# A change to a kernel

A Trainium2 kernel in Tile. Each change is traced through the code before it is run; then its result is given, and at the end why.

## The inputs

From the reference program:

~~~python
D_MODEL = 1024
BATCH = 1
SEQ = 1024
DEPTH = 1
DEC_BATCH = 8
DEC_SEQ = 8
PAST_LEN = 8192
PAGE_SIZE = 128
PLE_DIM = 256
D_FF = 2816
NORM_EPS = 1e-6
GDN_HEADS = 4
GDN_DK = 128
GDN_DV = 128
GDN_CONV = 4
GDN_CHUNK = 64
SWA_HEADS = 8
SWA_KV_HEADS = 2
SWA_HD = 64
WINDOW = 128
ROT_DIM = SWA_HD // 4
ROPE_THETA = 500000.0
GDN_QK_W = GDN_HEADS * GDN_DK
GDN_V_W = GDN_HEADS * GDN_DV
GDN_CONV_W = 2 * GDN_QK_W + GDN_V_W
SWA_Q_W = SWA_HEADS * SWA_HD
SWA_KV_W = SWA_KV_HEADS * SWA_HD
MIX_W = GDN_V_W + SWA_Q_W
IN_SIZES = (GDN_CONV_W, GDN_V_W, GDN_HEADS, GDN_HEADS, SWA_Q_W, SWA_KV_W, SWA_KV_W)
IN_W = sum(IN_SIZES)
kernel_name = 'hymba_gdn_swa_macaron_decode_step'
_first_inputs = setup_inputs
_narrow_inputs = setup_inputs
~~~

The reference program's inputs, by name, type and shape:

~~~text
x_prompt: float32 [1, 1024, 1024]
x_sample: float32 [8, 8, 1024]
state_gdn: float32 [1, 8, 4, 128, 128]
state_conv: float32 [1, 8, 3, 1536]
cache_swa_k: float32 [1, 8, 128, 2, 64]
cache_swa_v: float32 [1, 8, 128, 2, 64]
p_prompt: float32 [1, 1, 1024, 256]
p_sample: float32 [1, 8, 8, 256]
norm_ffn1: float32 [1, 1024]
ffn1_gu: float32 [1, 1024, 5632]
ffn1_down: float32 [1, 2816, 1024]
norm_mix: float32 [1, 1024]
w_in: float32 [1, 1024, 2824]
conv_w: float32 [1, 4, 1536]
a_log: float32 [1, 4]
dt_bias: float32 [1, 4]
gdn_norm: float32 [1, 128]
sinks: float32 [1, 8]
w_out: float32 [1, 1024, 1024]
norm_ffn2: float32 [1, 1024]
ffn2_gu: float32 [1, 1024, 5632]
ffn2_down: float32 [1, 2816, 1024]
norm_ple: float32 [1, 1024]
ple_proj: float32 [1, 256, 1024]
ple_gate: float32 [1, 1024, 1024]
norm_final: float32 [1024]
~~~

## The kernel

This version passes the check below. Parts that the changes do not touch are left out, as marked.

~~~python
from contextlib import ExitStack
import numpy as np
import concourse.bass as bass
import concourse.tile as tile
from concourse import mybir
from concourse._compat import with_exitstack
F32 = mybir.dt.float32
F32R = mybir.dt.float32r
I32 = mybir.dt.int32
AF = mybir.ActivationFunctionType
ALU = mybir.AluOpType
AX = mybir.AxisListType
PSUM = bass.MemoryType.PSUM
DRAM = bass.MemoryType.DRAM
P = 128
D = 1024
KD = D // P
SEQ = 1024
DB = 8
DT = 8
NS = DB * DT
NT = SEQ + NS
DFF = 2816
NF = DFF // P
NCH = 9
WIN = 128
PLE = 256
EPS = 1e-6
QW = NT // 4
HW = NT // 2
CH = [(i * QW, QW) for i in range(4)]
# ... lines 32 to 34 left out
BL = 32
G_F1, G_MIX, G_F2, G_PLE, G_FIN, G_GDN, G_CONV = 0, 8, 16, 24, 32, 40, 41
# ... lines 37 to 40 left out
CHAIN = ("so", "lv", "lvs", "pre", "go", "out", "qs")
OPT = dict(m=2, a=1, c=1, g=2, t=2, pkk0=1, pkk1=2, pdc0=0, pdc1=0, plv00=0, plv01=1, plv10=0, plv11=2, plv20=0, plv21=1, plv30=0,
# ... lines 43 to 45 left out
def _tables():
# ... lines 47 to 60 left out
    for half in range(2):
        new = np.where((kb == half * 4 + rb) & (kt <= rt), 0.0, NEG)
        items.append((f"dec{half}", np.concatenate([old, new], axis=1)))
    cols, off, at = [], {}, 0
# ... lines 65 to 80 left out
    return np.eye(P, dtype=np.float32), np.concatenate(cols, axis=1), off, rope, lower
def _lay_in(i):
    def columns(m):
        return m.reshape(NT, -1, P).transpose(2, 1, 0)
    def units(w):
# ... lines 86 to 91 left out
    wo = i["w_out"][0]
    wo = np.concatenate([wo[:512], wo[512:].reshape(2, 4, 64, D).transpose(1, 0, 2, 3).reshape(512, D)])
# ... lines 94 to 97 left out
    out = dict(
        x=columns(np.concatenate([i["x_prompt"][0], i["x_sample"].reshape(NS, D)])),
        p=columns(np.concatenate([i["p_prompt"][0, 0], i["p_sample"][0].reshape(NS, PLE)])),
        gu1=units(i["ffn1_gu"][0]), gu2=units(i["ffn2_gu"][0]),
        dn1=i["ffn1_down"][0].reshape(NF, P, D), dn2=i["ffn2_down"][0].reshape(NF, P, D),
# ... lines 103 to 128 left out
def decoder_layer(ctx: ExitStack, tc: tile.TileContext, mix_off, a, o):
    nc = tc.nc
    V, S, T, G = nc.vector, nc.scalar, nc.tensor, nc.gpsimd
    dr = ctx.enter_context(tc.tile_pool(name="dr", bufs=1, space=DRAM))
    def pool(st, name, bufs, side="left", space=None):
        kw = dict(space=space) if space is not None else dict(side=side)
        return st.enter_context(tc.tile_pool(name=name, bufs=bufs, reuse_waits="tile", **kw))
    cst = pool(ctx, "cst", 1)
    wr = pool(ctx, "wr", 4)
    wh = pool(ctx, "wh", 2)
    hs = pool(ctx, "hs", 3)
    xs = pool(ctx, "xs", 1)
    ident = cst.tile([P, P], F32, name="ident")
    ones_r = cst.tile([P, P], F32R, name="ones")
    ones = ones_r.bitcast(F32)
    vecs = cst.tile([P, NVEC], F32, name="vecs")
    gates, filled, fill = [], [0], [False]
    def mm(out, lhsT, rhs, start=True, stop=True):
        i = T.matmul(out, lhsT=lhsT, rhs=rhs, start=start, stop=stop)
        if fill[0] and OPT["q"]:
            at = filled[0] // OPT["q"]
            if at < len(gates):
                tc.add_manual_dep(i.ins, gates[at], NOSYNC, reason="fills the time up to the next step of the state")
                filled[0] += 1
        return i
# ... lines 154 to 159 left out
        V.tensor_scalar(out=y.bitcast(I32), in0=v.bitcast(I32), scalar1=-0.5, scalar2=float(0x5F3759DF),
                        op0=ALU.mult, op1=ALU.add)
        for _ in range(3):
# ... lines 163 to 166 left out
    def split(hi, lo, src, eng=V):
        S.copy(hi, src)
        eng.tensor_tensor(out=lo, in0=src, in1=hi.bitcast(F32), op=ALU.subtract)
    def raw_unit(src, cols=1024):
        raw = wr.tile([P, 1024], F32, tag="raw", name="raw")[:, :cols]
        nc.sync.dma_start(out=raw, in_=src)
        return raw
    def unit(src, eng=V):
        raw = raw_unit(src)
        w = wh.tile([P, 2, 1024], F32R, tag="t", name="t")
        split(w[:, 0], w[:, 1], raw, eng)
        return w[:, 0], w[:, 1]
    def acc3(ps, parts):
        n = len(parts)
        for idx, (whi, wlo, xhi, xlo) in enumerate(parts):
            mm(ps, whi, xhi, start=idx == 0, stop=False)
            mm(ps, whi, xlo, start=False, stop=False)
            mm(ps, wlo, xhi, start=False, stop=idx == n - 1)
    def blocks(w, n=KD):
        return [(w[0][:, k * P : (k + 1) * P], w[1][:, k * P : (k + 1) * P]) for k in range(n)]
    nc.scalar.dma_start(out=vecs, in_=a["vecs"])
    nc.scalar.dma_start(out=ident, in_=a["ident"])
    V.tensor_scalar(out=ones_r, in0=ident, scalar1=0.0, scalar2=1.0, op0=ALU.mult, op1=ALU.add)
    def slot(p, tag, shape, dtype=F32, name="s"):
        return p.tile([P] + shape, dtype, tag=tag, name=name)
    class Norm:
        def __init__(self, h, gcol):
            self.rows, self.gcol = h, gcol
            self.parts, self.acc = {}, [xs.tile([P, HW], F32, tag=f"r{c}", name=f"r{c}") for c in range(2)]
        def row(self, c, k, tp):
            src = self.rows[:, k, c * HW : (c + 1) * HW]
            g = vecs[:, self.gcol + k : self.gcol + k + 1]
            x = self.parts[c, k] = slot(xs, f"{'ab'[c]}{k}", [2, HW], F32R, "xn")
            S.activation(out=x[:, 0], in_=src, func=AF.Copy, scale=g)
            V.scalar_tensor_tensor(out=x[:, 1], in0=src, scalar=g, in1=x[:, 0].bitcast(F32), op0=ALU.mult, op1=ALU.subtract)
            if k == 0:
                S.activation(out=self.acc[c], in_=src, func=AF.Square)
            else:
# ... lines 205 to 230 stand in the diff
                                    scalar1=1.0 / D, scalar2=EPS, op0=ALU.mult, op1=ALU.add)
            r = rsqrt(cst, v, [P, nt], "nr")
# ... lines 233 to 259 stand in the diff
        wp = pool(up, tag + "w", 1, "right")
        tp = pool(up, tag + "t", 2, "right")
        ps = pool(up, tag + "ps", 8, space=PSUM)
        X, H = {}, {}
        PLACES = ([(xs, f"a{k}") for k in range(8)] + [(ys, f"y{k}") for k in range(6)],
                  [(ys, f"y{k}") for k in range(6, 14)] + [(xs, f"b{k}") for k in range(6)])
        def operands(c):
            if c == 0:
                hq = [[slot(ys, f"y{6 + 2 * i + j}", [KH, QW], name="hq") for j in range(2)] for i in range(2)]
            else:
                hq = [wh.tile([P, KD, QW], F32, tag="t", name="hq") for _ in range(2)]
                hq = [[h[:, :KH], h[:, KH:]] for h in hq]
            H[c] = hq
            for i in range(2):
                t0 = (2 * c + i) * QW
                for j in range(2):
                    for k in range(0, KH, 2 if c == 0 and i == 0 and not before else KH):
                        n = 2 if c == 0 and i == 0 and not before else KH
                        nc.sync.dma_start(out=hq[i][j][:, k : k + n], in_=src[:, j * KH + k : j * KH + k + n, t0 : t0 + QW])
            yield
            acc = tp.tile([P, HW], F32, tag="acc", name="acc", bufs=1)
            for i, eng in enumerate((G, V)):
# ... lines 282 to 293 stand in the diff
            places = dict(zip([(o, q) for o in ("B11", "B21", "B22", "T1", "T2", "T4", "T3") for q in range(2)], PLACES[c]))
            x = X[c] = {}
            def parts(o, src, eng=V):
                x[o] = tuple(slot(*places[o, q], [KH, QW], F32R, "hl"[q] + o) for q in range(2))
                split(*x[o], src, eng)
            for i in range(2):
                for j in range(2):
# ... lines 301 to 306 stand in the diff
                        parts("B22", hq[i][j], G)
                    yield
            (b11, b21), (b12, b22) = hq
# ... lines 310 to 344 stand in the diff
                I[c]["act"] = hs.tile([P, HW], F32, tag="row", name="act")
                I[c]["o0"], I[c]["o1"] = I[c]["act"][:, :QW], I[c]["act"][:, QW:]
            def product(i, *then):
                for c in cs2:
                    pt_ = ps.tile([P, 512], F32, tag="m", name="p" + WOPS[i])[:, :QW]
                    (wh_, wl), (xh, xl) = w[WOPS[i]], X[c][OPS[i]]
                    acc3(pt_, [(wh_[:, j * P : (j + 1) * P], wl[:, j * P : (j + 1) * P], xh[:, j], xl[:, j]) for j in range(KH)])
                    for out, x in then:
                        if x is None:
# ... lines 354 to 359 stand in the diff
                S.activation(out=I[c]["s0"], in_=I[c]["s0"], func=AF.Silu)
            product(2, ("u2", "p1"))
            product(3, ("u3", "u2"))
            product(4, ("o0", "u3"))
            for c in cs2:
                G.tensor_tensor(out=I[c]["o0"], in0=I[c]["s0"], in1=I[c]["o0"], op=ALU.mult)
            product(5, ("u3", "u3"), ("u2", "u2"))
            product(6, ("s1", "u2"))
            for c in cs2:
# ... lines 369 to 387 stand in the diff
                    g, x = vecs[:, gcol + k : gcol + k + 1], H[0][i][k // KH][:, k % KH]
                    hi, lo = (plain[k][:, q, i * QW : (i + 1) * QW] for q in range(2))
                    S.activation(out=hi, in_=x, func=AF.Copy, scale=g)
                    V.scalar_tensor_tensor(out=lo, in0=x, scalar=g, in1=hi.bitcast(F32), op0=ALU.mult, op1=ALU.subtract)
            def plain_product(w, i, name):
                pp_ = ps.tile([P, 512], F32, tag="m", name=name)[:, :QW]
                s = slice(i * QW, (i + 1) * QW)
                acc3(pp_, [w[k] + (plain[k][:, 0, s], plain[k][:, 1, s]) for k in range(KD)])
                return pp_
            def finish(f, i, act, pg_, pu):
                r, tg, tu = H["r", 0][:, i * QW : (i + 1) * QW], temp("p1"), temp("u2")
                V.tensor_tensor(out=tg, in0=pg_, in1=r, op=ALU.mult)
                S.activation(out=tg, in_=tg, func=AF.Silu)
                V.tensor_tensor(out=tu, in0=pu, in1=r, op=ALU.mult)
                G.tensor_tensor(out=act[:, i * QW : (i + 1) * QW], in0=tu, in1=tg, op=ALU.mult)
# ... lines 403 to 413 stand in the diff
            next(steps)
# ... lines 415 to 472 stand in the diff
                            xh, xl = (x[:, j, i * QW : (i + 1) * QW] for j in range(2))
# ... lines 474 to 481 stand in the diff
                        V.scalar_tensor_tensor(out=hm, in0=pd[m][i], scalar=0.5, in1=hm, op0=ALU.mult, op1=ALU.add)
                    end(c, q * KH + m)
        return st, end
    w_in = a["w_in"]
    scrH, scrO = (dr.tile([P, KD, NT], F32, name=n) for n in ("scrH", "scrO"))
    scrT = dr.tile([8, P, NT], F32, name="scrT")
    scrK = dr.tile([NT, 2, 512], F32, name="scrK")
# ... lines 489 to 492 left out
    scrD = dr.tile([NCH, P, 4, P], F32, name="scrD")
    scrY = dr.tile([NCH, P, 4, P], F32, name="scrY")
    scrZ = dr.tile([4, P, NT], F32, name="scrZ")
    scrQ = dr.tile([4, P, SEQ], F32, name="scrQ")
    scrG = dr.tile([8, P, NT], F32, name="scrG")
    def after(gcol, store=None):
        def start(h1, ps, fp, ys):
            nm = Norm(h1, gcol)
            def row(c, k):
# ... lines 502 to 513 stand in the diff
    pps = pool(ppst, "pps", OPT["m"], space=PSUM)
    pa = pool(ppst, "ppa", OPT["a"], space=PSUM)
    pc_ = pool(ppst, "ppc", OPT["c"], space=PSUM)
    pg = pool(ppst, "ppg", OPT["g"], space=PSUM)
    pw = pt = pool(ppst, "ppt", OPT["t"], space=PSUM)
# ... lines 519 to 521 left out
    pp = pool(rtop, "pp", 2, "right")
    mp = pool(rtop, "mp", 1, "right")
    def B(i, shape, name, dtype=F32):
        return big.tile([P] + shape, dtype, tag=f"b{i}", name=name)
    ctile = mp.tile([P, a["mixc"].shape[1]], F32, name="ctile")
    nc.sync.dma_start(out=ctile, in_=a["mixc"])
    def C(name):
        at, n = mix_off[name]
        return ctile[:, at : at + n]
    lmask = mp.tile([P, P + NS], F32R, name="lmask")
    lraw = B(12, [P + NS], "lraw")
    nc.sync.dma_start(out=lraw, in_=a["lower"])
    G.tensor_copy(lmask, lraw)
    ksT = mp.tile([P, NT], F32, name="ksT")
    vtok = mp.tile([P, NCH, P], F32, name="vtok")
    cs = {n: mp.tile([P, NCH, 4], F32, name="cs" + n) for n in ("sA", "nk", "kd", "egcn", "egc", "egl", "eq", "g")}
    gp = mp.tile([P, 2, NCH, 4], F32R, name="gp")
    eglS = mp.tile([P, DB, 4], F32, name="eglS")
    cvt_ = B(13, [12, 51], "cvt")
    cvs, cvo = cvt_[:, :, :24], cvt_[:, :, 24:]
    qd = mp.tile([P, DB, 4, DT], F32, name="qd")
    ss = mp.tile([P, NCH, 8], F32, name="ss")
    ab = mp.tile([P, NCH, 8], F32, name="ab")
    nc.scalar.dma_start(out=cvs, in_=a["sconv"])
    V.memset(ss, 1.0)
    V.memset(ab, 0.0)
    def proj_ps(ci, early):
# ... lines 549 to 585 stand in the diff
        G.memset(pre[:, 0:3], 0.0)
        G.tensor_copy(pre_s[:, :, 0:3], cvs[:, m].rearrange("p (b j) -> p b j", j=3))
        def ev_pre(pm, c0, wd, r):
            n = min(wd, SEQ - c0)
            V.tensor_tensor(out=pre[:, 3 + c0 : 3 + c0 + n], in0=pm[:, :n], in1=r[:, :n], op=ALU.mult)
# ... lines 591 to 597 stand in the diff
            wj = vecs[:, G_CONV + 12 * j + m : G_CONV + 12 * j + m + 1]
            for dst, src in ((cv[:, :SEQ], pre[:, j : j + SEQ]), (cv_s, pre_s[:, :, j : j + DT])):
                if j == 0:
                    S.activation(out=dst, in_=src, func=AF.Copy, scale=wj)
                else:
                    V.scalar_tensor_tensor(out=dst, in0=src, scalar=wj, in1=dst, op0=ALU.mult, op1=ALU.add)
# ... lines 604 to 610 stand in the diff
        if m >= 4:
            tok = B((14, 15)[m % 2], [8, P], "tok")
            tokS = B(16, [P], "tokS")[:NS]
        for t0 in range(0, NCH, 4):
            nt = min(4, NCH - t0)
            n = P if t0 < 8 else NS
            ptk = pt.tile([P, 4, P], F32, tag="t", name="ptk")
            for q in range(nt):
                T.transpose(ptk[:n, q], cv[:, (t0 + q) * P : (t0 + q) * P + n], ident)
            if m < 8:
                for q in range(nt):
                    junk = pp.tile([P, P], F32, tag="junk", name="junk", bufs=1)
                    S.activation(out=junk[:n], in_=ptk[:n, q], func=AF.Square, accum_out=ss[:n, t0 + q, m : m + 1])
            if m >= 4:
                if t0 < 8:
                    S.copy(tok[:, t0 : t0 + 4], ptk)
# ... lines 627 to 633 left out
        V.tensor_tensor(out=out, in0=x, in1=y, op=op)
    def scalars():
        tmp = B(12, [14, NCH, 4], "ctmp")
        x, t, s, s2, q, beta, sk, sV = (tmp[:, i] for i in range(8))
        tt(x, ab[:, :, 0:4], bc(vecs[:, G_DT : G_DT + 4], 1, NCH), ALU.add)
        V.scalar_tensor_tensor(out=t, in0=x, scalar=-1.0, in1=x, op0=ALU.mult, op1=ALU.max)
        S.activation(out=t, in_=t, func=AF.Exp, scale=-1.0)
        V.tensor_scalar(out=s, in0=t, scalar1=2.0, scalar2=None, op0=ALU.add)
# ... lines 642 to 644 left out
        V.tensor_scalar(out=q, in0=s2, scalar1=1.0 / 19.0, scalar2=None, op0=ALU.mult)
        for d in (17, 15, 13, 11, 9, 7, 5, 3):
            V.scalar_tensor_tensor(out=q, in0=q, scalar=1.0 / d, in1=s2, op0=ALU.add, op1=ALU.mult)
        V.scalar_tensor_tensor(out=q, in0=q, scalar=1.0, in1=s, op0=ALU.add, op1=ALU.mult)
        V.tensor_scalar(out=x, in0=x, scalar1=0.0, scalar2=None, op0=ALU.max)
        V.scalar_tensor_tensor(out=x, in0=q, scalar=2.0, in1=x, op0=ALU.mult, op1=ALU.add)
# ... lines 651 to 653 left out
        V.scalar_tensor_tensor(out=g, in0=x, scalar=-1.0, in1=bc(ea, 1, NCH), op0=ALU.mult, op1=ALU.mult)
        split(gp[:, 0], gp[:, 1], g)
        S.activation(out=beta, in_=ab[:, :, 4:8], func=AF.Exp, scale=-1.0)
        V.tensor_scalar(out=beta, in0=beta, scalar1=1.0, scalar2=None, op0=ALU.add)
        V.reciprocal(beta, beta)
        V.tensor_scalar(out=sk, in0=ss[:, :, 4:8], scalar1=EPS, scalar2=None, op0=ALU.add)
# ... lines 660 to 677 left out
        for dst, at in ((cs["egc"], 0), (cs["kd"], 64)):
# ... lines 679 to 684 left out
        V.tensor_scalar(out=cs["egcn"], in0=cs["egc"], scalar1=-1.0, scalar2=None, op0=ALU.mult)
    def q_scalars():
        V.tensor_scalar(out=cs["eq"], in0=ss[:, :, 0:4], scalar1=EPS, scalar2=128.0 * EPS, op0=ALU.add, op1=ALU.mult)
    def ntok(c):
        return P if c < 8 else NS
    def gps(name, w=P, key=None):
        at = OPT[key or name]
        return (pg, pa, pc_, pt, pps)[at].tile([P, 4, P], F32, tag="gactm"[at], name=name)[:, :, :w]
    def stage1(c):
        n, t0 = ntok(c), c * P
# ... lines 695 to 705 left out
        V.tensor_tensor(out=dec, in0=dec, in1=bc(Uc, 1, 4), op=ALU.mult)
# ... lines 707 to 739 left out
        V.tensor_tensor(out=t.rearrange("p h (b r) -> p h b r", b=nb), in0=bc(xc, 2, nb),
                        in1=bc(bc(m, 1, 4), 3, n // nb), op=ALU.mult)
    def load_x(t, c):
        n, src, q0, bl = (P, scrX, 4 * c, BL) if c < 8 else (NS, scrXs, 0, DT)
# ... lines 744 to 747 left out
    def levels(cs2, b0):
# ... lines 749 to 767 left out
        for b in (32, 64):
# ... lines 769 to 786 left out
            else:
                for j in R2:
                    pE, _ = bank(j, b)
# ... lines 790 to 798 left out
    def prep(s, c):
        n, t0 = ntok(c), c * P
# ... lines 801 to 822 left out
        return dict(c=c, n=n, t0=t0, v=v_, q=qk[:, :4], k=qk[:, 4:], qW=qk, XT=XT, KQ=KQ, kd=kd, vw=vw, oo=X[:n, 0], ot=Y[:, 0, :, :n])
    St = [None]
    stt = []
    def chain(I):
# ... lines 827 to 830 left out
        S1 = stt[0][:, c % 2]
# ... lines 832 to 867 left out
    def outp(I, alone=False):
# ... lines 869 to 880 left out
        V.scalar_tensor_tensor(out=mo, in0=mo, scalar=1.0 / P, in1=cs["eq"][:n, c], op0=ALU.mult, op1=ALU.add)
        ro = rsqrt(pp, mo, [n, 4], "ro")
        V.tensor_tensor(out=oo, in0=oo, in1=bc(ro, 2, P), op=ALU.mult)
        px = gps("pxg", n)
# ... lines 885 to 889 left out
    def sample_a(I, hh, slot):
# ... lines 891 to 893 left out
        pb = gps("pb").rearrange("p h q -> p (h q)")[:, : 2 * NS].rearrange("p (b w t) -> p b w t", w=2, t=DT)
# ... lines 895 to 898 left out
        G.tensor_tensor(out=S0, in0=S0, in1=bc(eglS[:, :, hh], 2, P), op=ALU.mult)
# ... lines 900 to 908 left out
        V.tensor_tensor(out=vm, in0=bc(I["vw"][:, hh], 1, DB), in1=bc(C("bm8")[:NS], 2, P), op=ALU.mult)
# ... lines 910 to 920 left out
        rot = pp.tile([P, NT], F32, tag="cv", name="rot")
# ... lines 922 to 925 left out
        G.tensor_tensor(out=rot, in0=rot, in1=trig[1], op=ALU.mult)
        V.tensor_tensor(out=x, in0=x, in1=trig[0], op=ALU.mult)
        V.tensor_tensor(out=dst, in0=x, in1=rot, op=ALU.add)
    def swa_k(w):
        xk = pp.tile([P, NT], F32, tag="pre", name="xk")
# ... lines 931 to 933 left out
    def swa_v(w):
        xv = pp.tile([P, NT], F32, tag="pre", name="xv")
        proj(w, plain(xv))
        for t0 in range(0, NCH, 4):
            nt = min(4, NCH - t0)
# ... lines 939 to 947 left out
        xq = pp.tile([P, NT], F32, tag="pre", name="xq")
# ... lines 949 to 952 left out
    def small(name, shape):
        return pp.tile([P] + shape, F32, tag=name, name=name)
    def softmax_out(e, mx, den, skc):
        V.tensor_tensor(out=e, in0=skc, in1=mx, op=ALU.subtract)
        S.activation(out=e, in_=e, func=AF.Exp)
        V.tensor_tensor(out=e, in0=e, in1=den, op=ALU.add)
# ... lines 959 to 980 left out
        V.tensor_scalar(out=nmx, in0=mx, scalar1=-1.0, scalar2=None, op0=ALU.mult)
# ... lines 982 to 986 left out
    def swa_b(g, u, sk, sc, pT, lo, mx, den, e, late):
# ... lines 988 to 992 left out
        for q in range(2):
            k0 = lo[q] // P
            px = bank("px", [2, 2, P], "px")
# ... lines 996 to 1008 left out
        V.tensor_tensor(out=os.rearrange("p q (k d) -> p q k d", k=2), in0=po, in1=bc(rd, 3, 64), op=ALU.mult)
        px = bank("pxo", [2, P], "pxo")
# ... lines 1011 to 1015 left out
    def swa(g, u, slot):
        wait.append(swa_a(g, u, slot))
        if len(wait) > 1:
            swa_b(*wait.pop(0))
    def swa_end():
        while wait:
            swa_b(*wait.pop(0))
# ... lines 1023 to 1031 left out
    def swa_sample(half, slot):
# ... lines 1033 to 1047 left out
        V.tensor_scalar(out=nmx, in0=mx, scalar1=-1.0, scalar2=None, op0=ALU.mult)
# ... lines 1049 to 1051 left out
        px = pw.tile([P, 2, 2, P], F32, tag="t", name="pxd")
# ... lines 1053 to 1065 left out
        V.tensor_tensor(out=os, in0=po, in1=bc(rd, 2, 64), op=ALU.mult)
# ... lines 1067 to 1072 left out
    def z_tile(m, w):
        cv = pp.tile([P, NT], F32, tag="cv", name="cvz")
        proj(w, plain(cv))
        S.activation(out=cv, in_=cv, func=AF.Silu)
        nc.scalar.dma_start(out=scrZ[m], in_=cv)
    def mix_split(k, late):
        c0, c1 = (HW, NT) if late else (0, HW)
        gt = pp.tile([P, NT], F32, tag="pre", name="gt")[:, c0:c1]
        nc.sync.dma_start(out=gt, in_=scrG[k, :, c0:c1])
        if k < 4:
            zt = pp.tile([P, NT], F32, tag="cv", name="zt")[:, c0:c1]
            nc.sync.dma_start(out=zt, in_=scrZ[k, :, c0:c1])
            (G if OPT["zp"] else V).tensor_tensor(out=gt, in0=gt, in1=zt, op=ALU.mult)
        x = oh[late, k] = slot(xs, f"{'ab'[late]}{k}", [2, HW], F32R, "oh")
        split(x[:, 0], x[:, 1], gt)
    def out_half(m, w, late, ps):
        w = blocks(w)
        row = hs.tile([P, HW], F32, tag="row", name="row")
        c0 = HW * late
        nc.sync.dma_start(out=row, in_=scrH[:, m, c0 : c0 + HW])
        for i in range(2):
            po = ps.tile([P, 512], F32, tag="m", name="pf")[:, :QW]
            s = slice(i * QW, (i + 1) * QW)
            fill[0] = True
            acc3(po, [w[k] + tuple(oh[late, k][:, j, s] for j in range(2)) for k in range(KD)])
            fill[0] = False
# ... lines 1099 to 1105 stand in the diff
    def go(c):
        chain(I[c])
    def out(c):
        outp(I[c], c == 0)
    def pre(i, c):
        I[c] = prep(i, c)
# ... lines 1112 to 1118 stand in the diff
            swa_q(m - 16, w)
        elif m == 20:
            trig = load_rope()
            swa_k(w)
        else:
            swa_v(w)
# ... lines 1125 to 1134 left out
    ops = dict(co=lambda m: conv_out(m, cvt[m]), sc=scalars, qs=q_scalars, s1=stage1, so=solve,
               lv=lambda i, b: levels((2 * i, 2 * i + 1), b), lvs=levels_sample, pre=lambda c, b: pre(b, c), go=go, out=out,
               end=end_state, cvo=conv_state, swa=swa, swe=swa_end, swl=swa_load, sws=swa_sample, sa=sam_a, sb=sam_b,
               so8=sam_out, ml=mix_split)
    first_tile = next(x[1] for x in ORDER if x[0] == "T")
    todo = [x for x in ORDER if x[0] in ("T", "wo")]
    rows_done = [x[1] for x in todo if x[0] == "wo"]
    todo += [("wf", m) for m in rows_done[:-2]]
    tiles = [x[1] for x in todo if x[0] == "T"]
    def weight(x):
        with tc.high_priority(OPT["hw"]) if OPT["hw"] else ExitStack():
            return unit((w_in if x[0] == "T" else a["w_out"])[x[1]], eng=G if OPT["wp"] and x[0] == "T" else V)
    ws = [weight(x) for x in todo[:2]]
    todo = todo[2:]
# ... lines 1149 to 1161 stand in the diff
                kept.append((x[0], w))
            else:
                next_weight()
        else:
            ahead = OPT["hc"] if op in CHAIN else OPT["hs"]
            with tc.high_priority(ahead) if ahead else ExitStack():
                ops[op](*x)
    for m in rows_done[:-2]:
        kept.append((m, None))
    def late_row(m, w):
        def go(ps):
            out_half(m, w or ws.pop(0), 1, ps)
            next_weight()
        return go
# ... lines 1176 to 1182 stand in the diff
    for k in range(kp):
        raw = slot(ys, f"y{k}", [NT], name="praw")
        nc.sync.dma_start(out=raw, in_=a["p"][:, k])
        for c in range(2):
            x = px[c, k] = slot(ys, f"y{2 + 2 * k + c}", [2, HW], F32R, "px")
            split(x[:, 0], x[:, 1], raw[:, c * HW : (c + 1) * HW], G)
    qws = []
    for j, i in enumerate((0, 4)):
        raw = wr.tile([P, 4, PLE], F32, tag="raw", name="qraw")
        nc.sync.dma_start(out=raw, in_=a["proj"][i : i + 4].rearrange("m p c -> p m c"))
        qw = [slot(ys, f"y{6 + 2 * j + q}", [4, PLE], F32R, "qw") for q in range(2)]
        split(*qw, raw)
        qws += [[(qw[0][:, m, k * P : (k + 1) * P], qw[1][:, m, k * P : (k + 1) * P]) for k in range(kp)] for m in range(4)]
    fa = slot(ys, "y10", [NT], name="fa")
    def ple(m, qs):
        gw = blocks(unit(a["gate"][m]))
        def product(q):
            pp_ = ps.tile([P, 512], F32, tag="m", name="pg")[:, :QW]
            acc3(pp_, [gw[k] + nm.x(q, k) for k in range(KD)])
            return pp_
        def finish(q, pg):
            s, i = slice(q * QW, (q + 1) * QW), slice(q % 2 * QW, q % 2 * QW + QW)
            pq = ps.tile([P, 512], F32, tag="m", name="pq")[:, :QW]
            acc3(pq, [qws[m][k] + (px[q // 2, k][:, 0, i], px[q // 2, k][:, 1, i]) for k in range(kp)])
            tg = fp.tile([P, QW], F32, tag="tmp", name="tg")
            V.tensor_tensor(out=tg, in0=pg, in1=nm.r(q), op=ALU.mult)
            S.activation(out=tg, in_=tg, func=AF.Sigmoid)
            V.tensor_tensor(out=tg, in0=tg, in1=pq, op=ALU.mult)
            V.tensor_tensor(out=h1[:, m, s], in0=h1[:, m, s], in1=tg, op=ALU.add)
            sq = fa[:, s] if m == 0 else fp.tile([P, HW], F32, tag="sq", name="sq")[:, :QW]
            S.activation(out=sq, in_=h1[:, m, s], func=AF.Square)
            if m:
# ... lines 1215 to 1223 stand in the diff
        s = slice(q * QW, (q + 1) * QW)
        for k in ks:
            hk = h1[:, k, s]
            g = vecs[:, G_FIN + k : G_FIN + k + 1]
            if k in pool_rows:
                G.tensor_tensor(out=hk, in0=hk, in1=nm.r(q), op=ALU.mult)
                S.activation(out=hk, in_=hk, func=AF.Copy, scale=g)
            else:
                V.scalar_tensor_tensor(out=hk, in0=hk, scalar=g, in1=nm.r(q) if r is None else r, op0=ALU.mult, op1=ALU.mult)
# ... lines 1233 to 1253 stand in the diff
    import concourse.bacc as bacc
    from concourse.bass_utils import run_bass_kernel_spmd
    nc = bacc.Bacc("TRN2", target_bir_lowering=False, num_devices=1, dynamic_dma_scratch_size=1024)
    arrays = _lay_in(inputs)
    arrays["ident"], arrays["mixc"], mix_off, arrays["rope"], arrays["lower"] = _tables()
    aps = {n: nc.dram_tensor("in_" + n, x.shape, mybir.dt.from_np(x.dtype), kind="ExternalInput").ap() for n, x in arrays.items()}
# ... lines 1260 to 1264 left out
~~~

## The check

Each version is built for the chip and then run in the instruction-level simulator with its race detector on. The run must end, and the outputs must be finite and agree with the reference within bounds. A version can fail by a data race, a semaphore race, a deadlock, NaN or inf, wrong values, a read of memory that it has not written, or a refusal by the build. The simulator fills memory that was never written with NaN and refuses most reads of bytes that still belong to an earlier tile. Tile gives a tile its slot at its first write; tiles of one tag take their slots in the order in which the code first writes them, while other ready work may be reordered; a deadlock over slots is found when the kernel is built.

## Change 1, to the kernel above

~~~diff
--- before.py
+++ after.py
@@ -205,26 +205,28 @@
                 sq = tp.tile([P, HW], F32, tag="sq", name="sq")
                 S.activation(out=sq, in_=src, func=AF.Square)
                 G.tensor_tensor(out=self.acc[c], in0=self.acc[c], in1=sq, op=ALU.add)
-        def sums(self, c, ps, tp):
-            for i, r in enumerate(rms(ps, tp, self.acc[c])):
+        def roots(self, c, ps, tag, dgs):
+            self.spread = roots(ps, tag, dgs, self.acc[c])
+        def sums(self, c):
+            for i, r in enumerate(self.spread()):
                 S.copy(self.acc[c][:, i * QW : (i + 1) * QW], r)
         def x(self, q, k):
             s = slice(q % 2 * QW, q % 2 * QW + QW)
             return self.parts[q // 2, k][:, 0, s], self.parts[q // 2, k][:, 1, s]
         def r(self, q):
             return self.acc[q // 2][:, q % 2 * QW : q % 2 * QW + QW]
-    def rms(ps, tp, acc):
+    def roots(ps, tag, dgs, acc):
         w = acc.shape[-1]
         nt = (w + P - 1) // P
         full = w // P
+        pss = ps.tile([P, 512], F32, tag=tag, name="pss")
+        for t in range(nt):
+            n = min(P, w - t * P)
+            mm(pss[:n, 2 * t : 2 * t + 2], acc[:, t * P : t * P + n], ones[:, 0:2])
         with tc.high_priority():
-            pss = ps.tile([P, 512], F32, tag="m", name="pss")
             v = cst.tile([P, NTT], F32, tag="nv", name="nv", bufs=2)[:, :nt]
             if w % P:
                 V.memset(v, 1.0)
-            for t in range(nt):
-                n = min(P, w - t * P)
-                mm(pss[:n, 2 * t : 2 * t + 2], acc[:, t * P : t * P + n], ones[:, 0:2])
             for n, t0, t1 in ((P, 0, full), (w % P, full, nt)):
                 if t1 > t0:
                     V.tensor_scalar(out=v[:n, t0:t1], in0=pss[:n, : 2 * nt].rearrange("p (t two) -> p t two", two=2)[:, t0:t1, 0],
@@ -233,27 +235,29 @@
             parts = cst.tile([P, 2, NTT], F32R, tag="np", name="np", bufs=2)[:, :, :nt]
             V.tensor_copy(parts[:, 0], r)
             V.tensor_tensor(out=parts[:, 1], in0=r, in1=parts[:, 0].bitcast(F32), op=ALU.subtract)
-            dgs = []
             for q, eng in enumerate((V, G)):
-                dg = tp.tile([P, HW], F32R, tag=f"dg{q}", name="dg", bufs=1)[:, :w]
+                dg = dgs[q] = dgs[q][:, :w]
                 rq = parts[:, q].bitcast(F32)
                 eng.tensor_tensor(out=dg[:, : full * P].rearrange("p (t q) -> p t q", q=P), in0=bc(ident, 1, full),
                                   in1=bc(rq[:, :full], 2, P), op=ALU.mult)
                 if full < nt:
                     eng.tensor_tensor(out=dg[:, full * P :], in0=ident[:, : w % P],
                                       in1=rq[:, full:].to_broadcast([P, w % P]), op=ALU.mult)
-                dgs.append(dg)
+        def spread():
             pbs = []
             for i in range(w // QW):
-                pb = ps.tile([P, 512], F32, tag="m", name="pb")[:, :QW]
+                pb = ps.tile([P, 512], F32, tag=tag, name="pb")[:, :QW]
                 for q in range(2):
                     mm(pb, ones_r, dgs[q][:, i * QW : (i + 1) * QW], start=q == 0, stop=q == 1)
                 pbs.append(pb)
-        return pbs
+            return pbs
+        return spread
+    def diagonals(tp):
+        return [tp.tile([P, HW], F32R, tag=f"dg{q}", name="dg", bufs=1) for q in range(2)]
     scrU = dr.tile([NF, P, NT], F32, name="scrU")
     OPS = ("B11", "B21", "T2", "T3", "T4", "T1", "B22")
     WOPS = ("A11", "A12", "S2", "S3", "A22", "S1", "S4")
-    HEAD = 3
+    HEAD = 4
     def ffn(w_gu, w_dn, gcol, tag, src, alone, last, before=()):
         st, up = ExitStack(), ExitStack()
         ys = pool(st, tag + "y", 1, "right")
@@ -282,12 +286,16 @@
                 sq = [slot(*((ys, f"y{10 + j}") if c == 0 else (xs, f"b{6 + j}")), [KH, QW], name="sq") for j in range(2)]
                 for j in range(2):
                     S.activation(out=sq[j], in_=hq[i][j], func=AF.Square)
+                    if c:
+                        yield
                 eng.tensor_tensor(out=sq[0], in0=sq[0], in1=sq[1], op=ALU.add)
                 eng.tensor_tensor(out=sq[0][:, :2], in0=sq[0][:, :2], in1=sq[0][:, 2:], op=ALU.add)
                 eng.tensor_tensor(out=acc[:, i * QW : (i + 1) * QW], in0=sq[0][:, 0], in1=sq[0][:, 1], op=ALU.add)
             yield
+            spread = roots(ps, "m", diagonals(tp), acc)
+            yield
             r = tp.tile([P, HW], F32, tag="r", name="r", bufs=1)
-            for i, pb in enumerate(rms(ps, tp, acc)):
+            for i, pb in enumerate(spread()):
                 S.copy(r[:, i * QW : (i + 1) * QW], pb)
             H["r", c] = r
             yield
@@ -301,6 +309,9 @@
                     for k in range(KH):
                         V.scalar_tensor_tensor(out=hq[i][j][:, k], in0=hq[i][j][:, k], scalar=vecs[:, gcol + j * KH + k : gcol + j * KH + k + 1],
                                                in1=r[:, i * QW : (i + 1) * QW], op0=ALU.mult, op1=ALU.mult)
+                        if k == 1:
+                            yield
+                    yield
                     if i == 0:
                         parts(("B11", "B21")[j], hq[i][j])
                     elif j:
@@ -310,35 +321,40 @@
             def minus(out, p_, m_, eng=V):
                 eng.tensor_tensor(out=out, in0=p_, in1=m_, op=ALU.subtract)
             minus(b11, b12, b11)
+            yield
             parts("T1", b11)
             yield
             minus(b12, b22, b12, G)
+            yield
             parts("T3", b12, G)
             yield
             minus(b22, b22, b11)
+            yield
             parts("T2", b22)
             yield
             minus(b21, b21, b22)
+            yield
             parts("T4", b21)
         def weights(f):
             g, u = (raw_unit(w_gu[f + NF * i]) for i in range(2))
             (a11, a12), (a21, a22) = ((x[:, :512], x[:, 512:]) for x in (g, u))
+            s1 = wp.tile([P, 512], F32, tag="s1", name="s1")
             w = {o: tuple(wp.tile([P, 512], F32R, tag=q + o, name=q + o) for q in ("h", "l")) for o in WOPS}
+            G.tensor_tensor(out=s1, in0=a22, in1=a21, op=ALU.add)
+            G.tensor_tensor(out=a21, in0=a11, in1=a21, op=ALU.subtract)
             split(*w["A11"], a11)
             split(*w["A12"], a12)
-            split(*w["A22"], a22)
-            G.tensor_tensor(out=a22, in0=a22, in1=a21, op=ALU.add)
-            G.tensor_tensor(out=a21, in0=a11, in1=a21, op=ALU.subtract)
-            G.tensor_tensor(out=a11, in0=a22, in1=a11, op=ALU.subtract)
+            G.tensor_tensor(out=a11, in0=s1, in1=a11, op=ALU.subtract)
+            G.tensor_tensor(out=a12, in0=a12, in1=a11, op=ALU.subtract)
             split(*w["S2"], a11)
             split(*w["S3"], a21)
-            split(*w["S1"], a22)
-            G.tensor_tensor(out=a12, in0=a12, in1=a11, op=ALU.subtract)
+            split(*w["A22"], a22)
+            split(*w["S1"], s1)
             split(*w["S4"], a12)
             return w
         def temp(n):
             return tp.tile([P, QW], F32, tag=n, name=n)
-        def hidden(f, w, cs2):
+        def hidden(f, w, cs2, tick=None):
             I = {}
             for c in cs2:
                 I[c] = {n: temp(n) for n in ("p1", "u2", "u3", "s0", "s1")}
@@ -354,6 +370,8 @@
                             S.copy(I[c][out], pt_)
                         else:
                             V.tensor_tensor(out=I[c][out], in0=I[c][x], in1=pt_, op=ALU.add)
+                if tick is not None:
+                    tick()
             product(0, ("p1", None))
             product(1, ("s0", "p1"))
             for c in cs2:
@@ -369,19 +387,31 @@
                 S.activation(out=I[c]["s1"], in_=I[c]["s1"], func=AF.Silu)
                 V.tensor_tensor(out=I[c]["o1"], in0=I[c]["s1"], in1=I[c]["u3"], op=ALU.mult)
                 nc.scalar.dma_start(out=scrU[f, :, c * HW : (c + 1) * HW], in_=I[c]["act"])
+        def spaced(steps, n, total):
+            at = [0, 0]
+            def tick():
+                at[0] += 1
+                while at[1] < total * at[0] // n:
+                    next(steps, None)
+                    at[1] += 1
+            return tick
         first = 0
         steps = operands(0)
         if before:
+            next(steps)
+            tick = spaced(steps, 7, 21)
             for i, row in enumerate(before):
                 row(ps)
-                if i:
-                    next(steps, None)
-            w0 = weights(0)
+                if i == 6:
+                    w0 = weights(0)
+                tick()
             for _ in steps:
                 pass
         else:
             first = HEAD
+            gw = blocks(unit(w_gu[0]))
             next(steps)
+            uw = blocks(unit(w_gu[NF]))
             plain = [slot(xs, f"b{k}", [2, HW], F32R, "xp") for k in range(KD)]
             def plain_parts(i):
                 for k in range(KD):
@@ -403,11 +433,10 @@
                 if i:
                     nc.scalar.dma_start(out=scrU[f, :, :HW], in_=act)
             def both(f):
-                return blocks(unit(w_gu[f])), blocks(unit(w_gu[NF + f]))
-            acts = [hs.tile([P, HW], F32, tag="row", name="act") for _ in range(HEAD)]
-            gw = blocks(unit(w_gu[0]))
+                return blocks(unit(w_gu[f], G)), blocks(unit(w_gu[NF + f], G))
+            def row():
+                return hs.tile([P, HW], F32, tag="row", name="act")
             plain_parts(0)
-            uw = blocks(unit(w_gu[NF]))
             p0 = [(plain_product(gw, 0, "pg"), plain_product(uw, 0, "pu"))]
             plain_parts(1)
             p0.append((plain_product(gw, 1, "pg"), plain_product(uw, 1, "pu")))
@@ -415,58 +444,71 @@
             gw, uw = both(1)
             p1 = plain_product(gw, 0, "pg"), plain_product(uw, 0, "pu")
             next(steps)
+            next(steps)
+            acts = [row(), row()]
             for i in range(2):
                 finish(0, i, acts[0], *p0[i])
             finish(1, 0, acts[1], *p1)
             finish(1, 1, acts[1], plain_product(gw, 1, "pg"), plain_product(uw, 1, "pu"))
-            next(steps)
-            next(steps)
+            tick = spaced(steps, 2 * HEAD - 5, 17)
             for f in range(2, HEAD):
                 gw, uw = both(f)
+                act = row()
                 for i in range(2):
-                    finish(f, i, acts[f], plain_product(gw, i, "pg"), plain_product(uw, i, "pu"))
+                    tick()
+                    finish(f, i, act, plain_product(gw, i, "pg"), plain_product(uw, i, "pu"))
             for _ in steps:
                 pass
             w0 = weights(first)
         steps = operands(1)
+        next(steps)
+        tick = spaced(steps, 7 * (alone - first), 26)
         for f in range(first, alone):
-            hidden(f, w0, (0,))
-            next(steps, None)
+            hidden(f, w0, (0,), tick)
             w0 = weights(f + 1)
-            next(steps, None)
         for _ in steps:
             pass
         for f in range(alone, NF):
             hidden(f, w0, (0, 1))
             w0 = weights((f + 1) % NF)
+        ROOM = (PLACES[0] + PLACES[1][:8], [(xs, f"b{k}") for k in range(8)] + PLACES[0][8:] + PLACES[1][:8])
+        rows = {}
+        def down_row(c, f):
+            a_ = hs.tile([P, HW], F32, tag="row", name="a")
+            nc.sync.dma_start(out=a_, in_=scrU[f, :, c * HW : (c + 1) * HW])
+            x = rows[c, f] = slot(*ROOM[c][f], [2, HW], F32R, "xa")
+            split(x[:, 0], x[:, 1], a_)
+        units = {}
+        def down_unit(q, f):
+            raw = wr.tile([P, 2, 512], F32, tag="raw", name="raw")
+            nc.sync.dma_start(out=raw, in_=w_dn[f : f + 2, :, q * 512 : (q + 1) * 512].rearrange("f p c -> p f c"))
+            w2 = units[q, f] = wh.tile([P, 2, 2, 512], F32R, tag="t", name="t")
+            split(w2[:, 0], w2[:, 1], raw)
+        ahead = 14
         for f in range(alone):
             hidden(f, w0, (1,))
             if f + 1 < alone:
                 w0 = weights(f + 1)
+            if f == alone - 2:
+                down_unit(0, 0)
+            for k in range(ahead * f // alone, ahead * (f + 1) // alone):
+                down_row(0, k)
         up.close()
         h1 = pool(st, tag + "h", 1, "right").tile([P, KD, NT], F32, name="h")
         fp = pool(st, tag + "f", 2, "right")
         ps = pool(st, tag + "pd", 8, space=PSUM)
-        ROOM = (PLACES[0] + PLACES[1][:8], [(xs, f"b{k}") for k in range(8)] + PLACES[0][8:] + PLACES[1][:8])
         end = last(h1, ps, fp, ys)
         for c in range(2):
-            s = slice(c * HW, (c + 1) * HW)
-            parts = []
             for q in range(2):
                 pd = [[ps.tile([P, 512], F32, tag="m", name="pd")[:, :QW] for _ in range(2)] for m in range(KH)]
                 for f in range(NF):
-                    if f % 2 == 0:
-                        raw = wr.tile([P, 2, 512], F32, tag="raw", name="raw")
-                        nc.sync.dma_start(out=raw, in_=w_dn[f : f + 2, :, q * 512 : (q + 1) * 512].rearrange("f p c -> p f c"))
-                        w2 = wh.tile([P, 2, 2, 512], F32R, tag="t", name="t")
-                        split(w2[:, 0], w2[:, 1], raw)
-                    if q == 0:
-                        a_ = hs.tile([P, HW], F32, tag="row", name="a")
-                        nc.sync.dma_start(out=a_, in_=scrU[f, :, s])
-                        x = slot(*ROOM[c][f], [2, HW], F32R, "xa")
-                        split(x[:, 0], x[:, 1], a_)
-                        parts.append(x)
-                    x = parts[f]
+                    if f % 2 == 0 and (q, f) not in units:
+                        down_unit(q, f)
+                    if (c, f) not in rows:
+                        down_row(c, f)
+                    w2, x = units[q, f // 2 * 2], rows[c, f]
+                    if f % 2:
+                        units.pop((q, f - 1))
                     for m in range(KH):
                         for i in range(2):
                             wh_, wl = (w2[:, j, f % 2, m * P : (m + 1) * P] for j in range(2))
@@ -474,8 +516,11 @@
                             mm(pd[m][i], wh_, xh, start=f == 0, stop=False)
                             mm(pd[m][i], wh_, xl, start=False, stop=False)
                             mm(pd[m][i], wl, xh, start=False, stop=f == NF - 1)
-                    if f == 1 and q == 0:
+                    if f == 10 and q == 0:
+                        s = slice(c * HW, (c + 1) * HW)
                         nc.sync.dma_start(out=h1[:, :, s], in_=src[:, :, s])
+                    if c and not q and f in (6, 9):
+                        end.sums(f == 9)
                 for m in range(KH):
                     for i in range(2):
                         hm = h1[:, q * KH + m, (2 * c + i) * QW : (2 * c + i + 1) * QW]
@@ -502,12 +547,12 @@
                 nm.row(c, k, fp)
                 if store is not None:
                     nc.scalar.dma_start(out=store[:, k, c * HW : (c + 1) * HW], in_=h1[:, k, c * HW : (c + 1) * HW])
-                if k == KD - 1:
-                    nm.sums(c, ps, fp)
-            row.nm, row.env = nm, (h1, ps, fp, ys)
+            def sums(second):
+                nm.sums(0) if second else nm.roots(0, ps, "m", diagonals(fp))
+            row.nm, row.env, row.sums = nm, (h1, ps, fp, ys), sums
             return row
         return start
-    fst, nm = ffn(a["gu1"], a["dn1"], G_F1, "f1", a["x"], 10, after(G_MIX, scrH))
+    fst, nm = ffn(a["gu1"], a["dn1"], G_F1, "f1", a["x"], 14, after(G_MIX, scrH))
     nm = nm.nm
     fst.close()
     ppst = ExitStack()
@@ -549,37 +594,50 @@
         p, tag = (((pg, "g"), (pg, "g"), (pc_, "c"), (pa, "a"))[early + ci] if early + ci < 4 else (pps, "m"))
         return p.tile([P, 512], F32, tag=tag, name="pm")
     def proj(w, evac, early=4):
-        fill[0] = True
         ws = blocks(w)
-        for ci, (c0, wd) in enumerate(CH):
+        def part(ci):
+            fill[0] = True
+            c0, wd = CH[ci]
             pm = proj_ps(ci, early)[:, :wd]
             acc3(pm, [ws[k] + nm.x(ci, k) for k in range(KD)])
             evac(pm, c0, wd, nm.r(ci))
-        fill[0] = False
+            fill[0] = False
+        if joint[0] is not None:
+            joint[0].append(part)
+        else:
+            for ci in range(len(CH)):
+                part(ci)
+    joint = [None]
     def plain(dst):
         def ev(pm, c0, wd, r):
             V.tensor_tensor(out=dst[:, c0 : c0 + wd], in0=pm, in1=r, op=ALU.mult)
         return ev
     def logits():
-        abT = pp.tile([16, NT], F32, tag="pre", name="abT")
+        abT = B(16, [NT], "abT")[:16]
         raw = raw_unit(a["w_ab"].rearrange("p k f -> p (k f)"), 8 * KD).rearrange("p (k f) -> p k f", k=KD)
         w2 = mp.tile([P, KD, 16], F32R, name="w2")
         split(w2[:, :, :8], w2[:, :, 8:], raw)
-        for ci, (c0, wd) in enumerate(CH):
-            pm = proj_ps(ci, 0)[:16, :wd]
+        def part(ci):
+            c0, wd = CH[ci]
+            pm = proj_ps(ci % 2, 0)[:16, :wd]
             for k in range(KD):
                 hi, lo = nm.x(ci, k)
                 mm(pm, w2[:, k], hi, start=k == 0, stop=False)
                 mm(pm[:8], w2[:, k, :8], lo, start=False, stop=k == KD - 1)
+            if ci == 2:
+                nm.sums(1)
             V.tensor_tensor(out=abT[:, c0 : c0 + wd], in0=pm, in1=nm.r(ci)[:16], op=ALU.mult)
-        px = pt.tile([P, 512], F32, tag="t", name="pa")
-        for t in range(NCH):
-            n = P if t < 8 else NS
-            T.transpose(px[:n, 16 * t : 16 * t + 16], abT[:, t * P : t * P + n], ident[:16, :16])
-        for n, t0, t1 in ((P, 0, 8), (NS, 8, 9)):
-            v = px[:n, 16 * t0 : 16 * t1].rearrange("p (t e) -> p t e", e=16)
-            V.tensor_copy(ab[:n, t0:t1], v[:, :, :8])
-            V.tensor_tensor(out=ab[:n, t0:t1], in0=ab[:n, t0:t1], in1=v[:, :, 8:], op=ALU.add)
+        def end():
+            px = pt.tile([P, 512], F32, tag="t", name="pa")
+            for t in range(NCH):
+                n = P if t < 8 else NS
+                T.transpose(px[:n, 16 * t : 16 * t + 16], abT[:, t * P : t * P + n], ident[:16, :16])
+            for n, t0, t1 in ((P, 0, 8), (NS, 8, 9)):
+                v = px[:n, 16 * t0 : 16 * t1].rearrange("p (t e) -> p t e", e=16)
+                V.tensor_copy(ab[:n, t0:t1], v[:, :, :8])
+                V.tensor_tensor(out=ab[:n, t0:t1], in0=ab[:n, t0:t1], in1=v[:, :, 8:], op=ALU.add)
+        joint[0].append(part)
+        return end
     def conv_in(m, w):
         pre = pp.tile([P, 3 + SEQ + DB * 11], F32, tag="pre", name="pre")
         pre_s = pre[:, 3 + SEQ :].rearrange("p (b t) -> p b t", b=DB)
@@ -591,7 +649,8 @@
             if n < wd:
                 V.tensor_tensor(out=pre_s[:, :, 3:11], in0=pm[:, n:].rearrange("p (b t) -> p b t", t=DT),
                                 in1=r[:, n:].rearrange("p (b t) -> p b t", t=DT), op=ALU.mult)
-        proj(w, ev_pre)
+        proj(w, ev_pre, 4 if joint[0] is None else 2 if m == first_tile else 4)
+        yield
         cv = pp.tile([P, NT], F32, tag="cv", name="cv")
         cv_s = cv[:, SEQ:].rearrange("p (b t) -> p b t", t=DT)
         for j in range(4):
@@ -604,7 +663,7 @@
         S.activation(out=cv, in_=cv, func=AF.Silu)
         G.tensor_copy(cvo[:, m, :3], pre[:, SEQ : SEQ + 3])
         G.tensor_copy(cvo[:, m, 3:].rearrange("p (b j) -> p b j", j=3), pre_s[:, :, 8:11])
-        return cv
+        cvt[m] = cv
     def conv_out(m, cv):
         if m < 8:
             nc.scalar.dma_start(out=scrT[m], in_=cv)
@@ -1099,7 +1158,6 @@
             dst = row[:, i * QW : (i + 1) * QW]
             V.tensor_tensor(out=dst, in0=dst, in1=po, op=ALU.add)
         nc.scalar.dma_start(out=scrO[:, m, c0 : c0 + HW], in_=row)
-    logits()
     cvt, I, sS = {}, {}, {}
     trig, wait, cache = None, [], []
     units = [0]
@@ -1112,7 +1170,8 @@
     def tile_(m, w):
         nonlocal trig
         if m < 12:
-            cvt[m] = conv_in(m, w)
+            for _ in conv_in(m, w):
+                pass
         elif m < 16:
             z_tile(m - 12, w)
         elif m < 20:
@@ -1149,13 +1208,32 @@
     def next_weight():
         if todo:
             ws.append(weight(todo.pop(0)))
+    joint[0] = []
+    lend = logits()
+    ends = [conv_in(m, w) for m, w in zip(tiles[:2], ws)]
+    for e in ends:
+        next(e)
+    parts_, joint[0] = joint[0], None
+    for half in range(2):
+        if half:
+            nm.roots(1, pt, "t", [B(b, [HW], "dg", F32R) for b in (14, 15)])
+        for part in parts_:
+            for ci in (2 * half, 2 * half + 1):
+                part(ci)
+    lend()
+    early = dict(zip(tiles[:2], ends))
+    del ws[:2]
+    for _ in range(2):
+        next_weight()
     kept = []
     for op, *x in ORDER:
-        if op in ("T", "wo"):
+        if op == "T" and x[0] in early:
+            for _ in early[x[0]]:
+                pass
+        elif op in ("T", "wo"):
             w = ws.pop(0)
             if op == "T":
                 tile_(x[0], w)
-                tiles.pop()
             else:
                 out_half(x[0], w, 0, pps)
             if op == "wo" and x[0] in rows_done[-2:]:
@@ -1176,7 +1254,7 @@
     ppst.close()
     rtop.close()
     right.close()
-    fst, row = ffn(a["gu2"], a["dn2"], G_F2, "f2", scrO, 8, after(G_PLE), [late_row(*x) for x in kept])
+    fst, row = ffn(a["gu2"], a["dn2"], G_F2, "f2", scrO, 10, after(G_PLE), [late_row(*x) for x in kept])
     nm, (h1, ps, fp, ys) = row.nm, row.env
     kp = PLE // P
     px = {}
@@ -1215,9 +1293,11 @@
                 (V if m == KD - 1 else G).tensor_tensor(out=fa[:, s], in0=fa[:, s], in1=sq, op=ALU.add)
         for q, pg in [(q, product(q)) for q in qs]:
             finish(q, pg)
-    def final_r(q0, n):
-        r = rms(ps, fp, fa[:, q0 * QW : (q0 + n) * QW])
-        for i in range(n):
+    def final_roots(q0, n):
+        return roots(ps, "m", diagonals(fp), fa[:, q0 * QW : (q0 + n) * QW])
+    def final_r(q0, spread):
+        r = spread()
+        for i in range(len(r)):
             S.copy(nm.r(q0 + i), r[i])
         return r
     def final(q, ks, pool_rows, r=None):
@@ -1233,21 +1313,27 @@
             nc.sync.dma_start(out=o["y"][:, k, s], in_=hk)
     for m in range(KD):
         ple(m, (0, 1))
+        if m == 1:
+            nm.roots(1, ps, "m", diagonals(fp))
+        if m == 2:
+            nm.sums(1)
     rest = []
     for q in (2, 3):
         for m in range(KD):
             ple(m, (q,))
-            if m == 0:
-                final_r(*((0, 2) if q == 2 else (2, 1)))
+            if m == 1:
+                spread = final_roots(*((0, 2) if q == 2 else (2, 1)))
+            if m == 2:
+                final_r(0 if q == 2 else 2, spread)
                 rest = [(i, k) for i in ((0, 1) if q == 2 else (2,)) for k in range(KD)]
-            else:
-                for _ in range(3 if q == 2 else 2):
+            if m > 2:
+                for _ in range(4 if q == 2 else 2):
                     if rest:
                         i, k = rest.pop(0)
                         final(i, (k,), (0, 1, 3, 4, 6))
     for i, k in rest:
         final(i, (k,), ())
-    r = final_r(3, 1)
+    r = final_r(3, final_roots(3, 1))
     final(3, range(KD), (2, 5), r[0])
     fst.close()
 def kernel(**inputs):
~~~

### Trace

1. The hunks, in order.
 - `rms` becomes `roots` (pss matmuls, v, parts, dg) plus a closure `spread` (pb matmuls). `HEAD` goes from 3 to 4.
 - `operands` gains yields.
 - `weights` adds tag `s1` in `wp` and is reordered.
 - `hidden` takes `tick`. `spaced` is new.
 - The HEAD branch draws its `act` rows later.
 - `down_row` and `down_unit` prefetch before `up.close()`.
 - `end.sums` runs at c=1, q=0, f=6 and f=9.
 - `alone` becomes 14 and 10.
 - The mixer collects `part` closures for logits and two convolutions. abT moves to `b16`, with dg tiles in `b14` and `b15`.
 - The final norm splits into `final_roots` and `final_r`.

2. `weights`: is any operand overwritten before its read? s1 = a22+a21, then a21 = a11−a21, then the splits of the original a11 and a12, then a11 = s1−a11 and a12 = a12−a11. A22 is split from an untouched a22. The old code gave S1 = a22+a21, S2 = S1−a11, S3 = a11−a21, S4 = a12−S2. All match. All operands are SBUF, which GpSimd may access.

3. Space in `ffn`, since s1 adds 2048 bytes:
 - `xs`: 16·4352 + 2·2176 = 73984
 - `wr`: 16384
 - `wh`: 2·8704 = 17408
 - `hs`: 6528
 - `ys`: 14·4352 = 60928
 - `wp`: 14·2048 + 2048 = 30720
 - `tp`: 10880 + acc 2176 + r 2176 + dg 4352 = 19584

 The sum is 225536. The Trainium skill gives 229376 active bytes per partition, and the builder call asks for a 1024 scratch, leaving about 2,650 for `cst`. Ident, ones and vecs take about 1536, and the small norm tiles a few hundred more. It is tight but fits on these lines. The temporaries of `rsqrt` are left out.

4. HEAD branch: does `H["r", 0]` exist before `finish`? The nexts are one at the start, one after p0, and two after p1. The generator's yields are DMA, squares, roots, then r with `H["r", c] = r`. Four nexts reach the fourth yield, so r is written. `plain_parts` reads hq before the in-place scaling, which starts with the later ticks. PSUM: p0 holds 4 banks, p1 2, pss 1, pb 2. That is nine for eight, but pss is released once v is read, and the pb tiles come after it.

5. `hs` has three buffers: acts[0], acts[1], then the rows for f=2 and f=3. The fourth waits for acts[0]'s store, which is earlier code. Closed.

6. Step counts. operands(0) after its first yield has squares, roots and r, then 4·3, then seven in the differences. That is 22 yields. `spaced(steps, 7, 21)` over eight late rows asks for 24, and `next(steps, None)` tolerates exhaustion. The `for _ in steps` loop drains the rest in every branch. For c=1 the four extra yields fit the same pattern, drained before f=alone. X[c] is therefore complete before `hidden` reads it.

7. Interleaving with late rows: oh[1,k] sits in `b0..b7`, while operands(0) writes `a*`, y0..y5, hq in y6..y9 and sq in y10, y11. These are disjoint. It reads only the first half of scrO, stored by the late=0 rows; late rows store the other half. Closed.

8. Prefetch: `down_row(0, k)` runs for k=0..13 during hidden(f, w0, (1,)). Do the scrU rows exist, and are the slots free? Rows c=0 are stored for f<alone in the first loops and for the others in the (0,1) loop, all before. ROOM[0][0..13] is PLACES[0], holding X[0], whose last readers are in the (0,1) loop. `up.close()` does not touch xs, ys, hs or wh. `down_unit(0,0)` takes a `t` slot after hq of c=1 was consumed. `units.pop` at odd f forces a reload for c=1, so (0,0) is not stale.

9. `end.sums` at c=1, q=0: pd is 4·2 = 8 tiles in a pool of 8, all first written at f=0. At f=6 pss is a ninth tile. Is this a deadlock? pss needs one pd tile evacuated, which needs the matmuls of f=7..21. Those depend on `rows`, `units` and their own pd, on nothing from pss, so they are other ready work and can go first. The order of tag `m` is pd(q=0), pss, pb, pb, pd(q=1).
 - Does pd's evacuation need pss? It needs h1, loaded at f=10. No.
 - Does pss need later work? It needs acc[0], complete once rows (0,k) are done; those wait for c=0, q=1 only.
 - Does pss or pb need something of q=1, whose pd tiles come behind them in the tag? row(1,k) waits for `b{k}`, read in q=1, but neither pss nor pb waits for that row; besides a slot, which the evacuation of pd(q=0) frees, pb needs dg.

 No cycle. The same out-of-order release already occurs in the base: row(1,0) writes a new `b0` tile before, in code, q=1 reads the old one.

10. acc hazards: `roots` reads acc[0], and `sums` overwrites it by S.copy from pb, which depends on dg, which depends on pss. Tile orders the rest by its tile tracking. Rows c=1 use acc[1].

11. acc[1] is rooted in the mixer: `nm.roots(1, pt, "t", …)` at half 1. The first part in `parts_` is logits, because `logits()` appends before the convolutions. At ci=2 it calls `nm.sums(1)` before reading `nm.r(2)`. Convolutions read r(2) and r(3) later. In half 0 only r(0) and r(1) are read, ready since f=9. `pt` has 2 slots: pss is freed by v, then pb0 and pb1 are copied out; px follows.

12. Mixer buffers: two `pre` tiles fit `pp` with bufs=2, as abT left that tag. abT in `b16` and dg in `b14`/`b15` precede tok and tokS in code, so later owners wait. `b14` (4096 bytes) holds 2176. The size of `b16` before is left out, so that total cannot be formed. PSUM targets: `proj_ps(ci % 2, 0)` gives pg, the first convolution gives pc, pa, pps, and the second gives pps.

13. Weights: the first two units serve the convolutions, `del ws[:2]`, two next_weight calls refill, and the early branch pops nothing. The third T pops its own unit. That the first two of `todo` are convolution tiles rests on ORDER, left out.

14. Tail: nm.roots(1) at m=1 and sums(1) at m=2 precede ple with q=2. `final_r(0, …)` overwrites r(0), r(1) after all ple(0,1). `final_r(2, …)` overwrites r(2) during q=3, while r(3) stays. `rest`: 16 items at 4 for five m's, then 8 at 2 for five. All are consumed. dg0/dg1 with bufs=1 are reused only after the earlier spread.

15. Weighing: the riskiest access is pss against eight live pd banks, closed by the independence of the f=7..21 matmuls from pss. What remains is the narrow SBUF sum, the size of `b16` and the left-out ORDER. The forecast is that it passes.

Verdict before the run: it passes the check (chance of passing: 77 in 100).

### Result

The version passed the check. It also gave the right result on a Trainium2 chip.

## Why change 1 passed

A near version produced NaN or inf:

~~~text
NonfiniteError: dt.float32@ab_9275_set+4:[[72, 128], [8, 9], [1, 4]]_acted has 1023 nonfinite elements, 22.200520833333336%
~~~

From that version to this one:

~~~diff
--- before.py
+++ after.py
@@ -625,4 +625,6 @@
                 mm(pm, w2[:, k], hi, start=k == 0, stop=False)
                 mm(pm[:8], w2[:, k, :8], lo, start=False, stop=k == KD - 1)
+            if ci == 2:
+                nm.sums(1)
             V.tensor_tensor(out=abT[:, c0 : c0 + wd], in0=pm, in1=nm.r(ci)[:16], op=ALU.mult)
         def end():
@@ -1216,7 +1218,5 @@
         if half:
             nm.roots(1, pt, "t", [B(b, [HW], "dg", F32R) for b in (14, 15)])
-        for i, part in enumerate(parts_):
-            if half and i == 1:
-                nm.sums(1)
+        for part in parts_:
             for ci in (2 * half, 2 * half + 1):
                 part(ci)
~~~

The riskiest spot is `acc[1]`, which serves two roles: raw sums of squares first, then, after `sums(1)`, the reciprocal roots that `nm.r(2)` and `nm.r(3)` return. No tracked dependency can catch a read placed too early, because the raw bytes are validly written. That follows from the code: `S.copy(self.acc[c]...)` overwrites the same tile. The order in which the code issues the copy and the reads decides.

Here `parts_` starts with the logits part. At `ci == 2` it runs `nm.sums(1)` before the line that multiplies `pm` by `nm.r(ci)[:16]`; both convolutions follow.

In the near version `if half and i == 1:` ran `nm.sums(1)` only after the logits part, at `i == 0`, had already taken `ci` 2 and 3. Those columns of `abT` were scaled by sums of squares. The message names `ab` from element 4, nine steps of 8 and four elements, acted: `S.activation(out=beta, in_=ab[:, :, 4:8], func=AF.Exp, scale=-1.0)`. Large negative values likely overflowed there. The counts fit: 1023 of 128·36 = 4608 is 22.2005 %. The second half has 544 tokens × 4 = 2176 such values, so 1023 is about 47 %, as roughly half negative would give.

The trace in hindsight. Step 11 decided it: "At ci=2 it calls `nm.sums(1)` before reading `nm.r(2)`", which is the line the near version lacked. Step 3 estimated `vecs` and left out the `rsqrt` temporaries; step 12 lacked the earlier size of `b16`; step 13 rested on the left-out `ORDER`. The pass settles these three doubts: the space suffices and the first two units fit the two early convolutions. It also settles step 9's question of a slot deadlock on `pss` against eight `pd` tiles. The chip run gave the right result too.

To carry over. When a change splits a computation that later overwrites its own accumulator in place, list every reader of the finished value in issue order and check that the finishing call comes before the first one, since dependency tracking accepts the stale but written value.
